# A change to a kernel

A Trainium2 kernel in Tile. Each change is traced through the code before it is run; then its result is given, and at the end why.

## The inputs

From the reference program:

~~~python
D_MODEL = 2048
BATCH = 1
SEQ = 256
DEPTH = 2
N_A_LAYERS = DEPTH // 2
N_B_LAYERS = DEPTH - N_A_LAYERS
EPS = 1e-6
GLA_HEADS = 4
GLA_DK = D_MODEL // 2 // GLA_HEADS
GLA_DV = D_MODEL // GLA_HEADS
GLA_GATE_RANK = 16
GLA_GATE_TAU = 16.0
GLA_CHUNK = 64
GLA_QK_W = GLA_HEADS * GLA_DK
GLA_V_W = GLA_HEADS * GLA_DV
GLA_IN_W = 2 * GLA_QK_W + 2 * GLA_V_W + GLA_GATE_RANK
SB_HEADS = 16
SB_HEAD_DIM = D_MODEL // SB_HEADS
SB_W = SB_HEADS * SB_HEAD_DIM
SB_BLOCK = 128
D_FF = -(-8 * D_MODEL // (3 * 256)) * 256
kernel_name = "yoco_gla_stick_breaking_hybrid"
_drawn_inputs = setup_inputs
def setup_inputs(seed: int = 0) -> dict:
    key = jax.random.key(seed)
    ks = jax.random.split(key, 20)
    f32 = jnp.float32
    def nrm(k, shape, fan_in):
        return jax.random.normal(k, shape, f32) * (fan_in ** -0.5)
    def gain(k, shape):
        return 1.0 + 0.01 * jax.random.normal(k, shape, f32)
    return {
        "x": jax.random.normal(ks[0], (BATCH, SEQ, D_MODEL), f32),
        "attn_norm_w": gain(ks[1], (DEPTH, D_MODEL)),
        "ffn_norm_w": gain(ks[2], (DEPTH, D_MODEL)),
        "gla_w_in": nrm(ks[3], (N_A_LAYERS, D_MODEL, GLA_IN_W), D_MODEL),
        "gla_w_gate_up": nrm(ks[4], (N_A_LAYERS, GLA_GATE_RANK, GLA_QK_W), GLA_GATE_RANK),
        "gla_b_gate": 0.1 * jax.random.normal(ks[5], (N_A_LAYERS, GLA_QK_W), f32),
        "gla_gnorm_w": gain(ks[6], (N_A_LAYERS, GLA_DV)),
        "gla_w_out": nrm(ks[7], (N_A_LAYERS, GLA_V_W, D_MODEL), GLA_V_W),
        "kv_norm_w": gain(ks[8], (D_MODEL,)),
        "sb_w_kv": nrm(ks[9], (D_MODEL, 2 * SB_W), D_MODEL),
        "sb_w_q": nrm(ks[10], (N_B_LAYERS, D_MODEL, SB_W), D_MODEL),
        "sb_w_out": nrm(ks[11], (N_B_LAYERS, SB_W, D_MODEL), SB_W),
        "ffn_w_gate_up": nrm(ks[12], (DEPTH, D_MODEL, 2 * D_FF), D_MODEL),
        "ffn_w_down": nrm(ks[13], (DEPTH, D_FF, D_MODEL), D_FF),
        "final_norm_w": gain(ks[14], (D_MODEL,)),
    }
def setup_inputs(seed=0):
    import zlib
    import numpy as np
    out = dict(_drawn_inputs(seed))
    spreads = {}
    factors = {'attn_norm_w': 4.212,
     'ffn_norm_w': 18.287,
     'gla_gnorm_w': 22.982,
     'kv_norm_w': 187.646,
     'final_norm_w': 173.097}
    for name, (base, spread) in spreads.items():
        noise = np.random.default_rng([zlib.crc32(name.encode()), seed]).standard_normal(out[name].shape)
        drawn = base * np.exp(spread * noise) if base else spread * noise
        out[name] = __import__('jax').numpy.asarray(drawn.astype(out[name].dtype))
    for name, factor in factors.items():
        out[name] = (out[name] * factor).astype(out[name].dtype)
    return out
~~~

## The kernel

This version passes the check below.

~~~python
from contextlib import ExitStack
import concourse.bass as bass
import concourse.tile as tile
from concourse import mybir
from concourse._compat import with_exitstack
from concourse.masks import make_identity
F32 = mybir.dt.float32
F32R = mybir.dt.float32r
I32 = mybir.dt.int32
U8 = mybir.dt.uint8
AF = mybir.ActivationFunctionType
ALU = mybir.AluOpType
PSUM = bass.MemoryType.PSUM
P = 128
D = 2048
S = 256
NT = S // P
KD = D // P
NB = 512
NCB = D // NB
EPS = 1e-6
GH = 4
GDK = 256
GDV = 512
GKT = GH * GDK // P
TAU = 16.0
RANK = 16
QKW = GH * GDK
VW = GH * GDV
GIN = 2 * QKW + 2 * VW + RANK
SH = 16
HD = 128
DFF = 5632
LEVELS = (128, 64, 32, 16, 8, 4, 2, 1)
NEG = -1.0e30
PASSES = ((0, 1, 2, 3), (4, 5, 6, 7), (8, 9, 10))
@with_exitstack
def trunk_kernel(
    ctx: ExitStack,
    tc: tile.TileContext,
    x: bass.AP,
    attn_norm_w: bass.AP,
    ffn_norm_w: bass.AP,
    gla_w_in: bass.AP,
    gla_w_gate_up: bass.AP,
    gla_b_gate: bass.AP,
    gla_gnorm_w: bass.AP,
    gla_w_out: bass.AP,
    kv_norm_w: bass.AP,
    sb_w_kv: bass.AP,
    sb_w_q: bass.AP,
    sb_w_out: bass.AP,
    ffn_w_gate_up: bass.AP,
    ffn_w_down: bass.AP,
    final_norm_w: bass.AP,
    out: bass.AP,
):
    nc = tc.nc
    v, a, pe, g = nc.vector, nc.scalar, nc.tensor, nc.gpsimd
    const = ctx.enter_context(tc.tile_pool(name="const", bufs=1))
    xt = ctx.enter_context(tc.tile_pool(name="xt", bufs=2))
    wraw = ctx.enter_context(tc.tile_pool(name="wraw", bufs=4))
    wsp = ctx.enter_context(tc.tile_pool(name="wsp", bufs=3))
    stat = ctx.enter_context(tc.tile_pool(name="stat", bufs=2))
    ps_acc = ctx.enter_context(tc.tile_pool(name="ps_acc", bufs=4, space=PSUM))
    ps_tr = ctx.enter_context(tc.tile_pool(name="ps_tr", bufs=2, space=PSUM))
    ps_x = ctx.enter_context(tc.tile_pool(name="ps_x", bufs=2, space=PSUM))
    h = const.tile([P, NT, D], F32, name="h")
    def load_x(nb):
        for t in range(NT):
            nc.sync.dma_start(h[:, t, nb * NB : (nb + 1) * NB], x[t * P : (t + 1) * P, nb * NB : (nb + 1) * NB])
    ident = const.tile([P, P], F32, name="ident")
    make_identity(nc, ident)
    ones = const.tile([P, P], F32, name="ones")
    g.memset(ones, 1.0)
    neg_half = const.tile([P, NT], F32, name="neg_half")
    g.memset(neg_half, -0.5)
    rows = (("attn0", attn_norm_w[0], 16), ("ffn0", ffn_norm_w[0], 16), ("kv", kv_norm_w, 16), ("attn1", attn_norm_w[1], 16),
            ("ffn1", ffn_norm_w[1], 16), ("gnorm", gla_gnorm_w, 4), ("bgate", gla_b_gate, 8))
    gains = const.tile([P, sum(n for _, _, n in rows)], F32, name="gains")
    col = {}
    def load_gains(rows, at, name, eng=nc.sync):
        n_rows = sum(n for _, _, n in rows)
        gains_in = const.tile([n_rows, P], F32, name=name)
        o = 0
        for key, src, n in rows:
            eng.dma_start(gains_in[o : o + n, :], src.rearrange("(n p) -> n p", p=P))
            col[key] = at + o
            o += n
        gps = ps_tr.tile([P, 512], F32, name="tr")
        pe.transpose(gps[:, :n_rows], gains_in, ident[:n_rows, :n_rows])
        v.tensor_copy(gains[:, at : at + n_rows], gps[:, :n_rows])
    def gain(key, k):
        return gains[:, col[key] + k : col[key] + k + 1]
    def load_w(ap, k0, nk, c0, ncol, dst=None):
        raw = wraw.tile([P, 1024], F32, name="raw")
        hi, lo = dst or (wsp.tile([P, 1024], F32R, name="hi"), wsp.tile([P, 1024], F32R, name="lo"))
        n = nk * ncol
        nc.sync.dma_start(
            raw[:, :n].rearrange("p (k c) -> p k c", k=nk),
            ap[k0 * P : (k0 + nk) * P, c0 : c0 + ncol].rearrange("(k p) c -> p k c", p=P),
        )
        a.copy(hi[:, :n], raw[:, :n])
        v.tensor_tensor(lo[:, :n], raw[:, :n], hi.bitcast(F32)[:, :n], ALU.subtract)
        return (hi[:, :n].rearrange("p (k c) -> p k c", k=nk), lo[:, :n].rearrange("p (k c) -> p k c", k=nk))
    def gemm_tok(w_ap, kt, lhs, c0, evac, k_row0=0, before=None):
        acc = [ps_acc.tile([P, NB], F32, name="acc") for _ in range(NT)]
        k0 = 0
        while k0 < kt:
            nk = 1 if before is not None and k0 < 2 else 2
            hi, lo = load_w(w_ap, k_row0 + k0, nk, c0, NB)
            if before is not None:
                before(k0)
            for j in range(nk):
                k = k0 + j
                for t in range(NT):
                    xh, xl = lhs(k, t)
                    for n, (l, r) in enumerate(((xh, hi), (xh, lo), (xl, hi))):
                        pe.matmul(acc[t], l, r[:, j, :], start=(k == 0 and n == 0), stop=(k == kt - 1 and n == 2))
            k0 += nk
        for t in range(NT):
            evac(t, acc[t])
    def gemm_tok_in_turn(w_ap, kt, lhs, c0, evac, k_row0):
        wh, wl = (w.rearrange("p (n a) c -> p n (a c)", n=4) for w in xt_pair())
        parts = []
        for i, k0 in enumerate(range(0, kt, 2)):
            parts.append(load_w(w_ap, k_row0 + k0, 2, c0, NB, (wh[:, i, :], wl[:, i, :]) if i < 4 else None))
        for t in range(NT):
            acc = ps_acc.tile([P, NB], F32, name="acc")
            for k in range(kt):
                xh, xl = lhs(k, t)
                hi, lo = (w[:, k % 2, :] for w in parts[k // 2])
                for n, (l, r) in enumerate(((xh, hi), (xh, lo), (xl, hi))):
                    pe.matmul(acc, l, r, start=(k == 0 and n == 0), stop=(k == kt - 1 and n == 2))
            evac(t, acc)
    def gemm_col(w_ap, c0, nct, rhs, evac):
        nk = 1024 // (nct * P)
        acc = [ps_acc.tile([P, NB], F32, name="acc") for _ in range(nct)]
        for k0 in range(0, KD, nk):
            hi, lo = load_w(w_ap, k0, nk, c0, nct * P)
            for j in range(nk):
                xh, xl = rhs(k0 + j)
                for c in range(nct):
                    cs = slice(c * P, (c + 1) * P)
                    first, last = k0 + j == 0, k0 + j == KD - 1
                    pe.matmul(acc[c][:, :S], hi[:, j, cs], xh, start=first, stop=False)
                    pe.matmul(acc[c][:, :S], hi[:, j, cs], xl, start=False, stop=False)
                    pe.matmul(acc[c][:, :S], lo[:, j, cs], xh, start=False, stop=last)
        for c in range(nct):
            evac(c, acc[c][:, :S])
    def xt_pair():
        return xt.tile([P, KD, S], F32R, name="xth"), xt.tile([P, KD, S], F32R, name="xtl")
    def split_scaled(dst_h, dst_l, src, scale):
        a.mul(dst_h, src, scale)
        v.scalar_tensor_tensor(dst_l, src, scale, dst_h.bitcast(F32), ALU.mult, ALU.subtract)
    def make_xt(src, nb, dsts):
        for j0 in (0, 2):
            tp = ps_tr.tile([P, 512], F32, name="tr")
            for j in (j0, j0 + 1):
                for t in range(NT):
                    o = (j - j0) * S + t * P
                    pe.transpose(tp[:, o : o + P], src(t)[:, j * P : (j + 1) * P], ident)
            for j in (j0, j0 + 1):
                k = nb * 4 + j
                for key, kk, xh, xl in dsts:
                    split_scaled(xh[:, k, :], xl[:, k, :], tp[:, (j - j0) * S : (j - j0 + 1) * S], gain(key, kk + (j if key == "gnorm" else k)))
    def sumsq(ss, src):
        junk = stat.tile([P, NB], F32, name="junk")
        a.activation(junk, src, AF.Square, accum_out=ss)
    def inv_rms(ss, n, name):
        nt = ss.shape[1]
        s = stat.tile([P, nt], F32, name=f"{name}_s")
        v.tensor_reduce(s, ss, axis=mybir.AxisListType.X, op=ALU.add)
        v.tensor_scalar(s, s, 1.0 / n, EPS, ALU.mult, ALU.add)
        r = stat.tile([P, nt], F32, name=f"{name}_r")
        g.tensor_tensor(r, s, neg_half[:, :nt], ALU.pow)
        return r
    def along_tokens(r, name):
        dg = stat.tile([P, NT, P], F32, name="diag", bufs=1)
        bp = ps_tr.tile([P, 512], F32, name="tr")
        for t in range(NT):
            v.tensor_scalar(dg[:, t, :], ident, r[:, t : t + 1], None, ALU.mult)
            pe.matmul(bp[:, t * P : (t + 1) * P], ones, dg[:, t, :], start=True, stop=True)
        b = stat.tile([P, S], F32, name=name, bufs=1)
        v.tensor_copy(b, bp[:, :S])
        return b
    def norm_block(ss, nb, dsts):
        for t in range(NT):
            sumsq(ss[:, t, nb : nb + 1], h[:, t, nb * NB : (nb + 1) * NB])
        make_xt(lambda t: h[:, t, nb * NB : (nb + 1) * NB], nb, dsts)
    def residual_gemm(w_ap, kt, lhs, k_row0, after=None, after_tile=None):
        for nb in range(NCB):
            def evac(t, acc, nb=nb):
                hs = h[:, t, nb * NB : (nb + 1) * NB]
                v.tensor_tensor(hs, acc, hs, ALU.add)
                if after_tile is not None:
                    after_tile(nb, t)
            if after_tile is not None and nb == NCB - 1:
                gemm_tok_in_turn(w_ap, kt, lhs, nb * NB, evac, k_row0)
            else:
                gemm_tok(w_ap, kt, lhs, nb * NB, evac, k_row0)
            if after is not None:
                after(nb)
    def ffn(layer, xh, xl, r, **after):
        w_gu, w_dn = ffn_w_gate_up[layer], ffn_w_down[layer]
        lhs = lambda k, t: (xh[:, k, t * P : (t + 1) * P], xl[:, k, t * P : (t + 1) * P])
        with tc.tile_pool(name=f"ffn{layer}", bufs=2) as fp:
            for blocks in PASSES:
                hid = []
                for b in blocks:
                    hh = fp.tile([P, 4, S], F32R, name="hid_h", bufs=4)
                    hl = fp.tile([P, 4, S], F32R, name="hid_l", bufs=4)
                    hid.append((hh, hl))
                    sg = [fp.tile([P, NB], F32, name="sg", bufs=4) for _ in range(NT)]
                    def evac_gate(t, acc, sg=sg):
                        a.activation(sg[t], acc, AF.Silu, scale=r[:, t : t + 1])
                    def evac_up(t, acc, sg=sg, hh=hh, hl=hl):
                        v.scalar_tensor_tensor(sg[t], acc, r[:, t : t + 1], sg[t], ALU.mult, ALU.mult)
                        tp = ps_tr.tile([P, 512], F32, name="tr")
                        for j in range(4):
                            pe.transpose(tp[:, j * P : (j + 1) * P], sg[t][:, j * P : (j + 1) * P], ident)
                        tv = tp.rearrange("p (j c) -> p j c", j=4)
                        ts = slice(t * P, (t + 1) * P)
                        a.copy(hh[:, :, ts], tv)
                        v.tensor_tensor(hl[:, :, ts], tv, hh.bitcast(F32)[:, :, ts], ALU.subtract)
                    gemm_tok(w_gu, KD, lhs, b * NB, evac_gate)
                    gemm_tok(w_gu, KD, lhs, DFF + b * NB, evac_up)
                def hid_lhs(k, t, hid=hid):
                    hh, hl = hid[k // 4]
                    ts = slice(t * P, (t + 1) * P)
                    return hh[:, k % 4, ts], hl[:, k % 4, ts]
                residual_gemm(w_dn, 4 * len(blocks), hid_lhs, blocks[0] * 4, **(after if blocks is PASSES[-1] else {}))
    w_in = gla_w_in[0]
    ah, al = xt_pair()
    a_rhs = lambda k: (ah[:, k, :], al[:, k, :])
    a_lhs = lambda k, t: (ah[:, k, t * P : (t + 1) * P], al[:, k, t * P : (t + 1) * P])
    oh, ol = xt_pair()
    load_gains(rows[:1], 0, "gains_a", a)
    load_x(0)
    with tc.tile_pool(name="gla", bufs=1) as gp:
        rg = gp.tile([P, NT, VW], F32, name="rg")
        ss = stat.tile([P, NT, NCB], F32, name="ss")
        r0 = None
        def first(k0):
            nonlocal r0
            nb = k0 // 4
            if k0 % 4 == 0:
                make_xt(lambda t: h[:, t, nb * NB : (nb + 1) * NB], nb, [("attn0", 0, ah, al)])
                if nb + 1 < NCB:
                    load_x(nb + 1)
                else:
                    load_gains(rows[1:], rows[0][2], "gains_b")
            if k0 in (8, 14):
                for b in ((0, 1) if k0 == 8 else (2, 3)):
                    for t in range(NT):
                        sumsq(ss[:, t, b : b + 1], h[:, t, b * NB : (b + 1) * NB])
            if k0 == 14:
                r0 = inv_rms(ss, D, "n")
        def r_block(nb, before=None):
            def evac_r(t, acc):
                a.mul(rg[:, t, nb * NB : (nb + 1) * NB], acc, r0[:, t : t + 1])
            gemm_tok(w_in, KD, a_lhs, 2 * QKW + VW + nb * NB, evac_r, before=before)
        r_block(0, first)
        r0_bc = along_tokens(r0, "r_bc")
        rq_bc = stat.tile([P, S], F32, name="rq_bc", bufs=1)
        v.tensor_scalar(rq_bc, r0_bc, GDK**-0.5, None, ALU.mult)
        HP = P // 2
        mk = gp.tile([P, len(LEVELS) - 1, HP], U8, name="mk")
        mf = gp.tile([P, HP], F32, name="mf")
        for n, m in enumerate(LEVELS[1:]):
            g.memset(mf, 1.0)
            blk = mf.rearrange("p (b c) -> p b c", c=m)
            g.affine_select(blk, blk, [[-2 * m, HP // m], [0, m]], ALU.is_ge, 0.0, base=0, channel_multiplier=1)
            g.affine_select(blk, blk, [[2 * m, HP // m], [0, m]], ALU.is_ge, 0.0, base=m - 1, channel_multiplier=-1)
            v.tensor_copy(mk[:, n, :], mf)
        mk_d = gp.tile([P, P], U8, name="mk_d")
        v.tensor_copy(mk_d, ident)
        tc.keep_in_program_order(a.preload_act_table_set("natural_log_exp_and_others"))
        gl = gp.tile([P, S], F32, name="gl")
        def evac_gl(c, acc):
            v.tensor_tensor(gl, acc, r0_bc, ALU.mult)
        gemm_col(w_in, GIN - P, 1, a_rhs, evac_gl)
        wgu = gp.tile([P, QKW], F32, name="wgu", tag="vt", bufs=2)
        g.memset(wgu, 0.0)
        nc.sync.dma_start(wgu[P - RANK : P, :], gla_w_gate_up[0])
        B = gp.tile([P, GKT, S], F32, name="B")
        ab = gp.tile([P, GKT, S], F32, name="lev", bufs=2)
        for k0 in range(0, GKT, 2):
            up = ps_x.tile([P, 512], F32, name="px")
            for j in (0, 1):
                k = k0 + j
                us = up[:, j * S : (j + 1) * S]
                pe.matmul(us, wgu[:, k * P : (k + 1) * P], gl, start=True, stop=True)
            for j in (0, 1):
                k = k0 + j
                us = up[:, j * S : (j + 1) * S]
                a.activation(ab[:, k, :], us, AF.Abs, bias=gain("bgate", k))
                v.tensor_scalar(B[:, k, :], us, gain("bgate", k), 0.0, ALU.add, ALU.min)
        a.activation(ab, ab, AF.Exp, scale=-1.0)
        a.activation(ab, ab, AF.Ln, bias=1.0)
        for k in range(GKT):
            v.tensor_tensor_scan(B[:, k, :], B[:, k, :], ab[:, k, :], 0.0, ALU.add, ALU.subtract)
        qt = gp.tile([P, GKT, S], F32, name="qt")
        kt = gp.tile([P, GKT, S], F32, name="kt")
        for dst, c0, sc in ((qt, 0, rq_bc), (kt, QKW, r0_bc)):
            for pr in range(GKT // 2):
                def evac_qk(c, acc, dst=dst, pr=pr, sc=sc):
                    v.tensor_tensor(dst[:, 2 * pr + c, :], acc, sc, ALU.mult)
                gemm_col(w_in, c0 + pr * 2 * P, 2, a_rhs, evac_qk)
        sc_in = gp.tile([P, GH, NT, P], F32, name="sc_in")
        sc_x = gp.tile([P, GH, P], F32, name="sc_x")
        v.memset(sc_in, 0.0)
        def level(n, m):
            if m:
                lev = gp.tile([P, GKT, S], F32, name="lev", bufs=2)
                two = lambda z, m=m: z.rearrange("p k (b c) -> p (k b) c", c=2 * m)
                Bv, lv, qv, kv = two(B), two(lev), two(qt), two(kt)
                nblk = GKT * S // (2 * m)
                v.tensor_tensor(lv, Bv, Bv[:, :, m - 1 : m].broadcast_to([P, nblk, 2 * m]), ALU.subtract)
                a.activation(lv[:, :, m:], lv[:, :, m:], AF.Exp, scale=1.0 / TAU)
                a.activation(lv[:, :, :m], lv[:, :, :m], AF.Exp, scale=-1.0 / TAU)
                v.tensor_tensor(lv[:, :, m:], lv[:, :, m:], qv[:, :, m:], ALU.mult)
                v.tensor_tensor(lv[:, :, :m], lv[:, :, :m], kv[:, :, :m], ALU.mult)
                lk, lq = lev, lev
            else:
                lk, lq = kt, qt
            if m == P:
                sp = ps_x.tile([P, 512], F32, name="px")
                for hd in range(GH):
                    for j in (0, 1):
                        pe.matmul(sp[:, hd * P : (hd + 1) * P], lk[:, 2 * hd + j, 0:P], lq[:, 2 * hd + j, P:S], start=j == 0, stop=j == 1)
                v.tensor_copy(sc_x, sp.rearrange("p (h c) -> p h c", h=GH))
                return
            if m:
                sp = ps_x.tile([P, 512], F32, name="px")
                for x8 in range(GH * NT):
                    hd, ts = x8 // NT, slice(x8 % NT * P, (x8 % NT + 1) * P)
                    for j in (0, 1):
                        later = lq[:, 2 * hd + j, ts].rearrange("p (b c) -> p b c", c=2 * m)[:, :, m:]
                        pe.matmul(sp[:, x8 * HP : (x8 + 1) * HP], lk[:, 2 * hd + j, ts], later, start=j == 0, stop=j == 1)
                v.copy_predicated(
                    sc_in.rearrange("p h t (b c) -> p (h t) b c", c=2 * m)[:, :, :, m:],
                    mk[:, n - 1 : n, :].rearrange("p x (b c) -> p x b c", c=m).broadcast_to([P, GH * NT, HP // m, m]),
                    sp.rearrange("p (x b c) -> p x b c", x=GH * NT, c=m),
                )
                return
            for h0 in (0, 2):
                sp = ps_x.tile([P, 512], F32, name="px")
                for x4 in range(4):
                    hd, ts = h0 + x4 // NT, slice(x4 % NT * P, (x4 % NT + 1) * P)
                    for j in (0, 1):
                        pe.matmul(sp[:, x4 * P : (x4 + 1) * P], lk[:, 2 * hd + j, ts], lq[:, 2 * hd + j, ts], start=j == 0, stop=j == 1)
                v.copy_predicated(
                    sc_in[:, h0 : h0 + 2].rearrange("p h t c -> p (h t) c"),
                    mk_d.rearrange("p (x c) -> p x c", x=1).broadcast_to([P, 4, P]),
                    sp.rearrange("p (x c) -> p x c", x=4),
                )
        levels = list(enumerate(LEVELS + (0,)))
        for nb in range(1, GH):
            for n, m in levels[(nb - 1) * 2 : nb * 2]:
                level(n, m)
            r_block(nb)
        for n, m in levels[(GH - 1) * 2 :]:
            level(n, m)
        a.activation(rg, rg, AF.Silu)
        for hd in range(GH):
            vt = gp.tile([P, NT, GDV], F32, name="vt", tag="vt", bufs=2)
            def evac_v(t, acc, vt=vt):
                a.mul(vt[:, t, :], acc, r0[:, t : t + 1])
            gemm_tok(w_in, KD, a_lhs, 2 * QKW + hd * NB, evac_v)
            og = [gp.tile([P, GDV], F32, name="og", bufs=2) for _ in range(NT)]
            sso = stat.tile([P, NT, 1], F32, name="sso")
            ops = []
            for t in range(NT):
                op = ps_x.tile([P, 512], F32, name="px")
                if t == 1:
                    pe.matmul(op, sc_x[:, hd, :], vt[:, 0, :], start=True, stop=False)
                pe.matmul(op, sc_in[:, hd, t, :], vt[:, t, :], start=t == 0, stop=True)
                sumsq(sso[:, t, :], op)
                ops.append(op)
            ro = inv_rms(sso, GDV, "o")
            for t in range(NT):
                v.scalar_tensor_tensor(og[t], ops[t], ro[:, t : t + 1], rg[:, t, hd * NB : (hd + 1) * NB], ALU.mult, ALU.mult)
            make_xt(lambda t, og=og: og[t], hd, [("gnorm", 0, oh, ol)])
    lhs_of = lambda xh, xl: (lambda k, t: (xh[:, k, t * P : (t + 1) * P], xl[:, k, t * P : (t + 1) * P]))
    fh, fl = xt_pair()
    ss = stat.tile([P, NT, NCB], F32, name="ss")
    residual_gemm(gla_w_out[0], KD, lhs_of(oh, ol), 0, lambda nb, ss=ss: norm_block(ss, nb, [("ffn0", 0, fh, fl)]))
    r1 = inv_rms(ss, D, "n")
    kh, kl = xt_pair()
    qh, ql = xt_pair()
    ss = stat.tile([P, NT, NCB], F32, name="ss")
    ffn(0, fh, fl, r1, after=lambda nb, ss=ss: norm_block(ss, nb, [("kv", 0, kh, kl), ("attn1", 0, qh, ql)]))
    r2 = inv_rms(ss, D, "n")
    r2_bc = along_tokens(r2, "r_bc")
    rq_bc = stat.tile([P, S], F32, name="rq_bc", bufs=1)
    v.tensor_scalar(rq_bc, r2_bc, HD**-0.5, None, ALU.mult)
    k_lhs = lhs_of(kh, kl)
    oh, ol = xt_pair()
    with tc.tile_pool(name="sb", bufs=1) as sp_:
        tc.keep_in_program_order(a.preload_act_table_set("natural_log_exp_and_others"))
        upto = sp_.tile([P, P], F32, name="upto")
        g.memset(upto, 1.0)
        g.affine_select(upto, upto, [[-1, P]], ALU.is_ge, 0.0, base=0, channel_multiplier=1)
        tri_r = sp_.tile([P, P], F32R, name="tri_r")
        v.tensor_copy(tri_r, upto)
        ones_r = sp_.tile([P, P], F32R, name="ones_r")
        v.tensor_copy(ones_r, ones)
        ZA, ZW = 2 * S, 3 * S
        pen = sp_.tile([P, ZW], F32, name="pen")
        g.memset(pen, 0.0)
        for o in (0, S, ZA, ZA + P):
            g.affine_select(pen[:, o : o + P], pen[:, o : o + P], [[1, P]], ALU.is_gt, NEG, base=0, channel_multiplier=-1)
        vv = sp_.tile([P, NT, D], F32, name="vv")
        for nb in range(NCB):
            def evac_v(t, acc, nb=nb):
                a.mul(vv[:, t, nb * NB : (nb + 1) * NB], acc, r2[:, t : t + 1])
            gemm_tok(sb_w_kv, KD, k_lhs, D + nb * NB, evac_v)
        kk = sp_.tile([P, SH, S], F32, name="kk")
        for pr in range(SH // 2):
            def evac_k(c, acc, pr=pr):
                v.tensor_tensor(kk[:, 2 * pr + c, :], acc, r2_bc, ALU.mult)
            gemm_col(sb_w_kv, pr * 2 * P, 2, lambda k: (kh[:, k, :], kl[:, k, :]), evac_k)
        def attend(pr, qp):
            za = ps_x.tile([P, 512], F32, name="px")
            zb = ps_x.tile([P, 512], F32, name="px")
            for c in (0, 1):
                pe.matmul(za[:, c * S : (c + 1) * S], kk[:, 2 * pr + c, 0:P], qp[:, c, :], start=True, stop=True)
                pe.matmul(zb[:, c * P : (c + 1) * P], kk[:, 2 * pr + c, P:S], qp[:, c, P:S], start=True, stop=True)
            z = sp_.tile([P, ZW], F32, name="z", bufs=2)
            v.tensor_tensor(z[:, :ZA], za, pen[:, :ZA], ALU.add)
            v.tensor_tensor(z[:, ZA:], zb[:, :S], pen[:, ZA:], ALU.add)
            e = sp_.tile([P, ZW], F32, name="e", bufs=2)
            a.activation(e, z, AF.Abs)
            a.activation(e, e, AF.Exp, scale=-1.0)
            a.activation(e, e, AF.Ln, bias=1.0)
            v.scalar_tensor_tensor(e, z, 0.0, e, ALU.max, ALU.add)
            fh_ = sp_.tile([P, ZW], F32R, name="fh", bufs=2)
            fl_ = sp_.tile([P, ZW], F32R, name="fl", bufs=2)
            a.copy(fh_, e)
            v.tensor_tensor(fl_, e, fh_.bitcast(F32), ALU.subtract)
            ca = ps_x.tile([P, 512], F32, name="px")
            cb = ps_x.tile([P, 512], F32, name="px")
            pe.matmul(ca, tri_r, fh_[:, :ZA], start=True, stop=False)
            pe.matmul(ca, tri_r, fl_[:, :ZA], start=False, stop=False)
            pe.matmul(cb[:, :S], tri_r, fh_[:, ZA:], start=True, stop=False)
            pe.matmul(cb[:, :S], tri_r, fl_[:, ZA:], start=False, stop=True)
            late = ca.rearrange("p (c t) -> p c t", c=2)[:, :, P:S]
            pe.matmul(late, ones_r, fh_[:, ZA:].rearrange("p (c t) -> p c t", c=2), start=False, stop=False)
            pe.matmul(late, ones_r, fl_[:, ZA:].rearrange("p (c t) -> p c t", c=2), start=False, stop=True)
            v.tensor_tensor(z[:, :ZA], z[:, :ZA], ca, ALU.subtract)
            v.tensor_tensor(z[:, ZA:], z[:, ZA:], cb[:, :S], ALU.subtract)
            a.activation(z, z, AF.Exp)
            op = ps_tr.tile([P, 512], F32, name="tr")
            for c in (0, 1):
                hs = slice((2 * pr + c) * HD, (2 * pr + c + 1) * HD)
                pe.matmul(op[:, c * S : (c + 1) * S], vv[:, 0, hs], z[:, c * S : (c + 1) * S], start=True, stop=False)
                pe.matmul(op[:, c * S + P : (c + 1) * S], vv[:, 1, hs], z[:, ZA + c * P : ZA + (c + 1) * P], start=False, stop=True)
            o2 = op.rearrange("p (c t) -> p c t", c=2)
            a.copy(oh[:, 2 * pr : 2 * pr + 2, :], o2)
            v.tensor_tensor(ol[:, 2 * pr : 2 * pr + 2, :], o2, oh.bitcast(F32)[:, 2 * pr : 2 * pr + 2, :], ALU.subtract)
        for pr in range(SH // 2):
            qp = sp_.tile([P, 2, S], F32, name="qp", bufs=2)
            def evac_q(c, acc, qp=qp):
                v.tensor_tensor(qp[:, c, :], acc, rq_bc, ALU.mult)
            gemm_col(sb_w_q[0], pr * 2 * P, 2, lambda k: (qh[:, k, :], ql[:, k, :]), evac_q)
            attend(pr, qp)
    fh, fl = xt_pair()
    ss = stat.tile([P, NT, NCB], F32, name="ss")
    residual_gemm(sb_w_out[0], KD, lhs_of(oh, ol), 0, lambda nb, ss=ss: norm_block(ss, nb, [("ffn1", 0, fh, fl)]))
    r3 = inv_rms(ss, D, "n")
    ss = stat.tile([P, NT, NCB], F32, name="ss")
    late = ctx.enter_context(tc.tile_pool(name="late", bufs=1))
    fw = late.tile([P, D], F32, name="fw")
    a.dma_start(fw, final_norm_w.rearrange("(o d) -> o d", o=1).broadcast_to([P, D]))
    def last(nb, t):
        hs = lambda b: h[:, t, b * NB : (b + 1) * NB]
        fs = lambda b: fw[:, b * NB : (b + 1) * NB]
        sumsq(ss[:, t, nb : nb + 1], hs(nb))
        if nb + 1 < NCB:
            v.tensor_tensor(hs(nb), hs(nb), fs(nb), ALU.mult)
            return
        r = inv_rms(ss[:, t : t + 1, :], D, "y")
        for b in range(NCB):
            if b == NCB - 1:
                v.scalar_tensor_tensor(hs(b), hs(b), r, fs(b), ALU.mult, ALU.mult)
            elif b % 2:
                a.mul(hs(b), hs(b), r)
            else:
                v.tensor_scalar(hs(b), hs(b), r, None, ALU.mult)
            nc.sync.dma_start(out[t * P : (t + 1) * P, b * NB : (b + 1) * NB], hs(b))
    ffn(1, fh, fl, r3, after_tile=last)
_INS = ['x', 'attn_norm_w', 'ffn_norm_w', 'gla_w_in', 'gla_w_gate_up', 'gla_b_gate', 'gla_gnorm_w', 'gla_w_out',
        'kv_norm_w', 'sb_w_kv', 'sb_w_q', 'sb_w_out', 'ffn_w_gate_up', 'ffn_w_down', 'final_norm_w']
def build(tc, aps):
    d = dict(zip(_INS, aps))
    d['x'] = d['x'].rearrange("b s d -> (b s) d")
    d['gla_b_gate'] = d['gla_b_gate'].rearrange("l d -> (l d)")
    d['gla_gnorm_w'] = d['gla_gnorm_w'].rearrange("l d -> (l d)")
    trunk_kernel(tc, *[d[n] for n in _INS], aps[-1].rearrange("b s d -> (b s) d"))
def kernel(**inputs):
    import numpy as _np
    import concourse.bacc as _bacc
    import concourse.tile as _tile
    from concourse import mybir as _mybir
    from concourse.bass_utils import run_bass_kernel_spmd as _run
    nc = _bacc.Bacc("TRN2", target_bir_lowering=False, num_devices=1)
    arrays, args = {}, []
    for name in _INS:
        arr = _np.ascontiguousarray(inputs[name])
        arrays[f"in_{name}_dram"] = arr
        args.append(nc.dram_tensor(f"in_{name}_dram", arr.shape, _mybir.dt.from_np(arr.dtype), kind="ExternalInput").ap())
    args.append(nc.dram_tensor("out_0_dram", (1, S, D), _mybir.dt.from_np(_np.dtype("float32")), kind="ExternalOutput").ap())
    with _tile.TileContext(nc, schedule_with_timeline_sim=True) as tc:
        build(tc, args)
    r = _run(nc, [arrays], core_ids=[0])
    return r.results[0]["out_0_dram"]
~~~

## The check

Each version is built for the chip and then run in the instruction-level simulator with its race detector on. The run must end, and the outputs must be finite and agree with the reference within bounds. A version can fail by a data race, a semaphore race, a deadlock, NaN or inf, wrong values, a read of memory that it has not written, or a refusal by the build. The simulator fills memory that was never written with NaN and refuses most reads of bytes that still belong to an earlier tile. Tile gives a tile its slot at its first write; tiles of one tag take their slots in the order in which the code first writes them, while other ready work may be reordered; a deadlock over slots is found when the kernel is built.

## Change 1, to the kernel above

~~~diff
--- before.py
+++ after.py
@@ -121,7 +121,7 @@
         for t in range(NT):
             evac(t, acc[t])
     def gemm_tok_in_turn(w_ap, kt, lhs, c0, evac, k_row0):
-        wh, wl = (w.rearrange("p (n a) c -> p n (a c)", n=4) for w in xt_pair())
+        wh, wl = (w.rearrange("p (n a) s c -> p n (a s c)", n=8)[:, i : i + 4] for w in xt_pair()[2:] for i in (0, 4))
         parts = []
         for i, k0 in enumerate(range(0, kt, 2)):
             parts.append(load_w(w_ap, k_row0 + k0, 2, c0, NB, (wh[:, i, :], wl[:, i, :]) if i < 4 else None))
@@ -133,23 +133,29 @@
                 for n, (l, r) in enumerate(((xh, hi), (xh, lo), (xl, hi))):
                     pe.matmul(acc, l, r, start=(k == 0 and n == 0), stop=(k == kt - 1 and n == 2))
             evac(t, acc)
-    def gemm_col(w_ap, c0, nct, rhs, evac):
+    def gemm_col(w_ap, c0, nct, xhl, dst, scale):
         nk = 1024 // (nct * P)
         acc = [ps_acc.tile([P, NB], F32, name="acc") for _ in range(nct)]
         for k0 in range(0, KD, nk):
             hi, lo = load_w(w_ap, k0, nk, c0, nct * P)
             for j in range(nk):
-                xh, xl = rhs(k0 + j)
+                both = xhl[:, k0 + j].rearrange("p s c -> p (s c)")
+                first, last = k0 + j == 0, k0 + j == KD - 1
                 for c in range(nct):
                     cs = slice(c * P, (c + 1) * P)
-                    first, last = k0 + j == 0, k0 + j == KD - 1
-                    pe.matmul(acc[c][:, :S], hi[:, j, cs], xh, start=first, stop=False)
-                    pe.matmul(acc[c][:, :S], hi[:, j, cs], xl, start=False, stop=False)
-                    pe.matmul(acc[c][:, :S], lo[:, j, cs], xh, start=False, stop=last)
+                    if not last:
+                        pe.matmul(acc[c], hi[:, j, cs], both, start=first, stop=False)
+                    pe.matmul(acc[c][:, :S], lo[:, j, cs], xhl[:, k0 + j, 0, :], start=False, stop=False)
+                    if last:
+                        pe.matmul(acc[c], hi[:, j, cs], both, start=False, stop=True)
+        part = stat.tile([P, 2, S], F32, name="part")
         for c in range(nct):
-            evac(c, acc[c][:, :S])
+            a.copy(part[:, c, :], acc[c][:, S:])
+            v.tensor_tensor(part[:, c, :], acc[c][:, :S], part[:, c, :], ALU.add)
+        g.tensor_tensor(dst, part[:, :nct, :], scale.rearrange("p (n c) -> p n c", n=1).broadcast_to([P, nct, S]), ALU.mult)
     def xt_pair():
-        return xt.tile([P, KD, S], F32R, name="xth"), xt.tile([P, KD, S], F32R, name="xtl")
+        t = xt.tile([P, KD, 2, S], F32R, name="xhl")
+        return t[:, :, 0, :], t[:, :, 1, :], t
     def split_scaled(dst_h, dst_l, src, scale):
         a.mul(dst_h, src, scale)
         v.scalar_tensor_tensor(dst_l, src, scale, dst_h.bitcast(F32), ALU.mult, ALU.subtract)
@@ -231,10 +237,9 @@
                     return hh[:, k % 4, ts], hl[:, k % 4, ts]
                 residual_gemm(w_dn, 4 * len(blocks), hid_lhs, blocks[0] * 4, **(after if blocks is PASSES[-1] else {}))
     w_in = gla_w_in[0]
-    ah, al = xt_pair()
-    a_rhs = lambda k: (ah[:, k, :], al[:, k, :])
+    ah, al, ahl = xt_pair()
     a_lhs = lambda k, t: (ah[:, k, t * P : (t + 1) * P], al[:, k, t * P : (t + 1) * P])
-    oh, ol = xt_pair()
+    oh, ol, _ = xt_pair()
     load_gains(rows[:1], 0, "gains_a", a)
     load_x(0)
     with tc.tile_pool(name="gla", bufs=1) as gp:
@@ -276,10 +281,8 @@
         mk_d = gp.tile([P, P], U8, name="mk_d")
         v.tensor_copy(mk_d, ident)
         tc.keep_in_program_order(a.preload_act_table_set("natural_log_exp_and_others"))
-        gl = gp.tile([P, S], F32, name="gl")
-        def evac_gl(c, acc):
-            v.tensor_tensor(gl, acc, r0_bc, ALU.mult)
-        gemm_col(w_in, GIN - P, 1, a_rhs, evac_gl)
+        gl = gp.tile([P, 1, S], F32, name="gl")
+        gemm_col(w_in, GIN - P, 1, ahl, gl, r0_bc)
         wgu = gp.tile([P, QKW], F32, name="wgu", tag="vt", bufs=2)
         g.memset(wgu, 0.0)
         nc.sync.dma_start(wgu[P - RANK : P, :], gla_w_gate_up[0])
@@ -290,7 +293,7 @@
             for j in (0, 1):
                 k = k0 + j
                 us = up[:, j * S : (j + 1) * S]
-                pe.matmul(us, wgu[:, k * P : (k + 1) * P], gl, start=True, stop=True)
+                pe.matmul(us, wgu[:, k * P : (k + 1) * P], gl[:, 0, :], start=True, stop=True)
             for j in (0, 1):
                 k = k0 + j
                 us = up[:, j * S : (j + 1) * S]
@@ -304,9 +307,7 @@
         kt = gp.tile([P, GKT, S], F32, name="kt")
         for dst, c0, sc in ((qt, 0, rq_bc), (kt, QKW, r0_bc)):
             for pr in range(GKT // 2):
-                def evac_qk(c, acc, dst=dst, pr=pr, sc=sc):
-                    v.tensor_tensor(dst[:, 2 * pr + c, :], acc, sc, ALU.mult)
-                gemm_col(w_in, c0 + pr * 2 * P, 2, a_rhs, evac_qk)
+                gemm_col(w_in, c0 + pr * 2 * P, 2, ahl, dst[:, 2 * pr : 2 * pr + 2, :], sc)
         sc_in = gp.tile([P, GH, NT, P], F32, name="sc_in")
         sc_x = gp.tile([P, GH, P], F32, name="sc_x")
         v.memset(sc_in, 0.0)
@@ -383,12 +384,12 @@
                 v.scalar_tensor_tensor(og[t], ops[t], ro[:, t : t + 1], rg[:, t, hd * NB : (hd + 1) * NB], ALU.mult, ALU.mult)
             make_xt(lambda t, og=og: og[t], hd, [("gnorm", 0, oh, ol)])
     lhs_of = lambda xh, xl: (lambda k, t: (xh[:, k, t * P : (t + 1) * P], xl[:, k, t * P : (t + 1) * P]))
-    fh, fl = xt_pair()
+    fh, fl, _ = xt_pair()
     ss = stat.tile([P, NT, NCB], F32, name="ss")
     residual_gemm(gla_w_out[0], KD, lhs_of(oh, ol), 0, lambda nb, ss=ss: norm_block(ss, nb, [("ffn0", 0, fh, fl)]))
     r1 = inv_rms(ss, D, "n")
-    kh, kl = xt_pair()
-    qh, ql = xt_pair()
+    kh, kl, khl = xt_pair()
+    qh, ql, qhl = xt_pair()
     ss = stat.tile([P, NT, NCB], F32, name="ss")
     ffn(0, fh, fl, r1, after=lambda nb, ss=ss: norm_block(ss, nb, [("kv", 0, kh, kl), ("attn1", 0, qh, ql)]))
     r2 = inv_rms(ss, D, "n")
@@ -396,7 +397,7 @@
     rq_bc = stat.tile([P, S], F32, name="rq_bc", bufs=1)
     v.tensor_scalar(rq_bc, r2_bc, HD**-0.5, None, ALU.mult)
     k_lhs = lhs_of(kh, kl)
-    oh, ol = xt_pair()
+    oh, ol, _ = xt_pair()
     with tc.tile_pool(name="sb", bufs=1) as sp_:
         tc.keep_in_program_order(a.preload_act_table_set("natural_log_exp_and_others"))
         upto = sp_.tile([P, P], F32, name="upto")
@@ -418,9 +419,7 @@
             gemm_tok(sb_w_kv, KD, k_lhs, D + nb * NB, evac_v)
         kk = sp_.tile([P, SH, S], F32, name="kk")
         for pr in range(SH // 2):
-            def evac_k(c, acc, pr=pr):
-                v.tensor_tensor(kk[:, 2 * pr + c, :], acc, r2_bc, ALU.mult)
-            gemm_col(sb_w_kv, pr * 2 * P, 2, lambda k: (kh[:, k, :], kl[:, k, :]), evac_k)
+            gemm_col(sb_w_kv, pr * 2 * P, 2, khl, kk[:, 2 * pr : 2 * pr + 2, :], r2_bc)
         def attend(pr, qp):
             za = ps_x.tile([P, 512], F32, name="px")
             zb = ps_x.tile([P, 512], F32, name="px")
@@ -461,11 +460,9 @@
             v.tensor_tensor(ol[:, 2 * pr : 2 * pr + 2, :], o2, oh.bitcast(F32)[:, 2 * pr : 2 * pr + 2, :], ALU.subtract)
         for pr in range(SH // 2):
             qp = sp_.tile([P, 2, S], F32, name="qp", bufs=2)
-            def evac_q(c, acc, qp=qp):
-                v.tensor_tensor(qp[:, c, :], acc, rq_bc, ALU.mult)
-            gemm_col(sb_w_q[0], pr * 2 * P, 2, lambda k: (qh[:, k, :], ql[:, k, :]), evac_q)
+            gemm_col(sb_w_q[0], pr * 2 * P, 2, qhl, qp, rq_bc)
             attend(pr, qp)
-    fh, fl = xt_pair()
+    fh, fl, _ = xt_pair()
     ss = stat.tile([P, NT, NCB], F32, name="ss")
     residual_gemm(sb_w_out[0], KD, lhs_of(oh, ol), 0, lambda nb, ss=ss: norm_block(ss, nb, [("ffn1", 0, fh, fl)]))
     r3 = inv_rms(ss, D, "n")
~~~

### Trace

1. Hunks in order.
 - `gemm_tok_in_turn`: `wh`, `wl` become two halves of one `xhl` tile instead of the tags `xth` and `xtl`.
 - `gemm_col`: takes a joint tile `xhl`, a `dst` and a `scale`. Its hi matmuls are 512 wide over a whole `acc` bank. A new tile `part` in pool `stat` (bufs=2) is added, with a ScalarE copy, a VectorE add and a GpSimd multiply.
 - `xt_pair`: one `[P, KD, 2, S]` F32R tile under tag `xhl`, returning two views and the tile.
 - Callers: unpack three values. `gl` becomes `[P, 1, S]`. The closures `evac_gl`, `evac_qk`, `evac_k` and `evac_q` are removed.

2. `wh, wl = (w.rearrange("p (n a) s c -> p n (a s c)", n=8)[:, i : i + 4] for w in xt_pair()[2:] for i in (0, 4))`. Does it yield exactly two items? `xt_pair()[2:]` holds one tile, and i takes 0 and 4, so there are two. With KD=16 and n=8, a is 2 and the last dimension is 2·2·256 = 1024. `wh[:, 0, :]` covers elements 0..1023, `wh[:, 3, :]` ends at 4095, and `wl` covers 4096..8191. The halves are disjoint, and `if i < 4` bounds the index. For the last pass kt is 12, giving six parts: four in this tile and two in `wsp`, which has three slots per tag.

3. Slots of tag `xhl`, two in all. The order of first writes is ahl, oh, fh, khl, qhl, oh, fh, then the in-turn tile.
 - fh needs ahl's slot, whose last reads are the `evac_v` gemms of the GLA part.
 - khl needs the first oh's slot, freed by `residual_gemm(gla_w_out[0], ...)`.
 - qhl needs fh's slot. It is first written in the `after` of the last pass, when every `w_gu` gemm has been issued.
 - The second oh takes khl's slot, and `attend` starts after the `kk` loop.
 - The second fh takes qhl's slot after the last q gemm.
 - The in-turn tile takes oh's slot after `sb_w_out`.

 No later tile must be written before the earlier one's last read, so no cycle forms.

4. Matmuls in `gemm_col`, nct=2, nk=4. At k=0: `pe.matmul(acc[c], hi[:, j, cs], both, start=first, stop=False)` with first=True covers all 512 columns of the bank, then the lo product accumulates on columns 0..255. At k=7 the same pair runs with start False. At k=15 the lo product comes first, then the wide one with stop=True. Every column is opened by the wide start and closed by the wide stop. For nct=1, nk is 8 and k0 is 0 then 8, with the same order. `both` is `[P, 512]`: `s` and `c` are adjacent in the tile, so the merge is contiguous. 512 fp32 columns is exactly one bank, legal by the Trainium skill's PSUM page. Four `acc` slots serve two per call.

5. Values. Columns 0..255 hold hi·xh + lo·xh, and columns 256..511 hold hi·xl. The sum is the earlier three-term product. `scale.rearrange("p (n c) -> p n c", n=1).broadcast_to([P, nct, S])` multiplies each column tile by the token scale, as the removed closures did. `rq_bc` goes to qt and qp, and `r0_bc` or `r2_bc` to the others, matching the old arguments.

6. Operand legality. `a.copy(part[:, c, :], acc[c][:, S:])` reads PSUM on ScalarE. The VectorE add has one PSUM input and one SBUF input. `g.tensor_tensor(dst, part[:, :nct, :], ...)` has only SBUF operands, so GpSimd does not touch PSUM. The two readers of a bank are ordered because the add reads the `part` bytes the copy wrote. For nct=1 only `part[:, :1, :]` is read, and that half was written.

7. Views: `oh.bitcast(F32)[:, 2 * pr : 2 * pr + 2, :]` is now on a strided view with row step 512. The element size is unchanged, so the same elements are named. `xh[:, k, t * P : (t + 1) * P]` remains unit-step within a row. `gl[:, 0, :]` is `[P, 256]`.

8. Does the new tile fit? `part` is 2·256·4 = 2048 bytes per partition, times bufs=2: 4096. Sums in bytes per partition, with small tiles padded to 32.
 - `const`: h 16384, ident 512, ones 512, neg_half 32, gains 384, gains_a 512, gains_b 512: 18848.
 - `xt`: 16·2·256·4 = 32768, times 2: 65536, equal to the old four 16384-byte slots.
 - `wraw`: 4·4096 = 16384.
 - `wsp`: 2 tags·3·4096 = 24576.
 - `stat`: junk 4096, diag 1024, r_bc 1024, rq_bc 1024, part 4096, small tiles (ss, sso, n_s, n_r, o_s, o_r, y_s, y_r at 64 each) 512: 11776.

 The outer pools total 137120.

9. `gla` pool: rg 16384, mk 448, mf 256, mk_d 128, gl 1024, vt tag 8192, B 8192, lev 2·8192 = 16384, qt 8192, kt 8192, sc_in 4096, sc_x 2048, og 2·2048 = 4096. The sum is 77632. Together: 137120 + 77632 = 214752 bytes.

10. Limit: the Trainium skill's SBUF page gives 224 KiB active less 16 KiB of descriptor scratch, about 208 KiB, which is 212992 bytes. The total exceeds it by 1760. Before the change it was 214752 − 4096 = 210656, which is 2336 below the limit and consistent with the kernel building. Could the small tiles account for the excess? All of them together are 512 bytes in `stat`, so even dropping them leaves 214240, still over. `gl` keeps its 1024 bytes and `xt` its 65536, so nothing shrinks to pay for `part`.

11. Do the other phases matter? `sb`: 512·3 + 3072 + 16384 + 16384 + 4·6144 + 4096 = 66048, below `gla`. `ffn`: 16384 + 16384 + 8192 = 40960, plus fw 8192 in the second layer. The overflow is only while `gla` is open, and there all five outer SBUF pools are open too.

12. Weighing. Slots, accumulation, engine rules and values all close. The space sum does not: two slots of `part` push the `gla` phase past the usable partition size, and that is met when the pools are placed, on every schedule and before any run. The remaining doubt is the exact reserved amount, stated as approximate. The forecast is that the build will refuse the kernel for lack of SBUF space.

Verdict before the run: the build refuses it (chance of passing: 9 in 100).

### Result

The version was refused by the build.

~~~text
ValueError: Not enough space for pool "gla" with 75.8125 kb per partition, max_allocated=0 in MemoryType.SB. There was 73.9375 kb per partition left
  Pool allocated at kernel.py:245
  line 512, in kernel: build(tc, args)
  line 497, in build: trunk_kernel(tc, *[d[n] for n in _INS], aps[-1].rearrange("b s d -> (b s) d"))
~~~

## Trying a fix

Steps 8 to 10 found this: "gla" needs 75.8125 kb, their 77632 bytes, but 73.9375 kb is left, a shortage of 1920 bytes. The new `part` takes 4096 over two `stat` slots. A repair must free 1920; dropping one slot frees 2048.

~~~diff
--- before.py
+++ after.py
@@ -149,5 +149,5 @@
                     if last:
                         pe.matmul(acc[c], hi[:, j, cs], both, start=False, stop=True)
-        part = stat.tile([P, 2, S], F32, name="part")
+        part = stat.tile([P, 2, S], F32, name="part", bufs=1)
         for c in range(nct):
             a.copy(part[:, c, :], acc[c][:, S:])
~~~

One slot raises the space left to 77760 bytes, 128 more than "gla" needs; `sb` and `ffn` need less. The next call's copy into `part` now waits for the GpSimd multiply of the previous call. That multiply depends only on earlier work, so no cycle arises. The thin margin, and faults in the joint views or the wide accumulation that the refusal hid, remain as risks; the trace found none there. Chance of passing: 88 in 100.

The patched version passed the check.

The pass confirms that `gla` fits with one slot of `part`, whose reuse raised no deadlock or race; the patched version was not run on a chip. The patch cures the fault for the check and keeps the rest of the change. It gives up overlap between one `gemm_col` call's multiply and the next call's copy. Cutting `junk` to one slot would also free 2048 bytes, which no run tested.

## Why change 1 failed

The deciding rule comes from the message: a pool must fit in what the open pools leave per partition. The Trainium skill's SBUF page gives only about 208 KiB usable. Before the change the closures read `acc` straight into the destination, so `stat` held no such scratch tile, and the pools fitted.

On a chip. The build refuses this version, so no program exists and nothing reaches a chip.

The trace in hindsight. Steps 8 to 10 decided it.

Step 10 subtracts correctly from 212992, but that is not this build's limit. Against the message the excess of 1760 becomes 1920 (77632 − 75712), and the room of 2336 before the change becomes 2176 (79808 − 77632). The outer pools recount to 137120, and with 75712 left that implies 212832, 160 bytes less. Where those 160 bytes go is not shown in the printed code.

The result settles the doubt about the reserved amount in step 12 for this build. The patched version keeps the matmul order, views and slots of steps 2 to 7 and clears the check, which supports their closing.

To carry over. When a change adds a tile under a tag of its own, multiply its bytes per partition by its slots: the tile's own `bufs` where it gives one, else the pool's. Add that to all the pools open at the same time, for the fullest phase, and compare the sum with the usable space. Treat the skill's 208 KiB as approximate.
